# A change to a kernel

A Trainium2 kernel in raw Bass. Each change is traced through the code before it is run; then its result is given, and at the end why.

## The inputs

From the reference program:

~~~python
D_MODEL = 1024
BATCH = 1
SEQ = 256
DEPTH = 1
MOBA_HEAD_DIM = 64
MOBA_HEADS = (D_MODEL // 2) // MOBA_HEAD_DIM
MOBA_WIDTH = MOBA_HEADS * MOBA_HEAD_DIM
MOBA_BLOCK = 256
MOBA_TOPK = 3
Q_BLOCK = 128
GLA_HEADS = 4
GLA_VAL_DIM = (D_MODEL // 2) // GLA_HEADS
GLA_KEY_DIM = GLA_VAL_DIM // 2
GLA_VWIDTH = GLA_HEADS * GLA_VAL_DIM
GLA_KWIDTH = GLA_HEADS * GLA_KEY_DIM
GLA_GATE_RANK = 16
GLA_GATE_TAU = 16.0
GLA_CHUNK = 64
MIX_WIDTH = MOBA_WIDTH + GLA_VWIDTH
IN_COLS = 3 * MOBA_WIDTH + 2 * GLA_KWIDTH + 2 * GLA_VWIDTH + GLA_GATE_RANK
D_FF = 256 * ((8 * D_MODEL // 3 + 255) // 256)
CONV_WIDTH = 3
ROPE_THETA = 10000.0
EPS = 1e-6
CHUNK = 64
D_FF_2 = 2816
FFN_RES_WEIGHT = 0.5
ADA_SUBLAYERS = 3
ADA_WIDTH = ADA_SUBLAYERS * 3 * D_MODEL
MLA_HEADS = 8
MLA_Q_RANK = 256
MLA_KV_RANK = 128
MLA_NOPE = 64
MLA_ROPE = 32
MLA_V = 64
CA_HEADS = 8
CA_HEAD_DIM = 64
CA_LEFT_CHUNKS = 8
CA_BAND = CA_LEFT_CHUNKS + 1
MAX_REL_DIST = 256
CA_WIDTH = CA_HEADS * CA_HEAD_DIM
def setup_inputs(seed=0):
    out = dict(first_inputs(seed))
    for name, value in second_inputs(seed + 1).items():
        if name != "x":
            out[name + "_2"] = value
    return out
def setup_inputs(seed=0):
    import zlib
    import numpy as np
    out = dict(_drawn_inputs(seed))
    spreads = {}
    factors = {'attn_norm_g': 2.708,
     'b_gate': 3.076,
     'gla_norm_g': 6.217,
     'ffn_norm_g': 3.948,
     'conv_b': 3.994,
     'final_norm_g': 2.769,
     'mla_q_norm_2': 8.0,
     'mla_kv_norm_2': 3.218,
     'rel_bias_2': 4.312,
     'ffn2_norm_2': 3.782}
    for name, (base, spread) in spreads.items():
        noise = np.random.default_rng([zlib.crc32(name.encode()), seed]).standard_normal(out[name].shape)
        drawn = base * np.exp(spread * noise) if base else spread * noise
        out[name] = __import__('jax').numpy.asarray(drawn.astype(out[name].dtype))
    for name, factor in factors.items():
        out[name] = (out[name] * factor).astype(out[name].dtype)
    return out
~~~

## The kernel

This version passes the check below. Parts that the changes do not touch are left out, as marked.

~~~python
from contextlib import ExitStack
import numpy as np
import concourse.bass as bass
from concourse import mybir
P = 128
D = 1024
S = 256
KC = D // P
DFF = 2816
FT = DFF // P
HALF = 1024
NSLOT = 4
# ... lines 13 to 17 left out
LEVELS = 7
# ... lines 19 to 30 left out
C_BR = C_IN2 + 18
# ... lines 32 to 52 left out
def build(nc, w, ada_w, x_in, cols_in, tab_in, gmask_in, glr_in, gup_in, bias_in, c_in, pos_in, out):
# ... lines 54 to 60 left out
    with ExitStack() as ctx:
        sb = lambda name, shape, dt=F32: ctx.enter_context(nc.sbuf_tensor(name, shape, dt))
        sem = lambda name: ctx.enter_context(nc.semaphore(name))
# ... lines 64 to 67 left out
        xn = sb("xn", [P, KC, S])
# ... lines 69 to 76 left out
        ident = sb("ident", [P, P])
# ... lines 78 to 81 left out
        def phase(names, early=()):
            made = {}
            def place(tensors):
                guards = [nc.sbuf_tensor(n, s, d) for n, s, d in tensors]
                for (n, _, _), g in zip(tensors, guards):
                    made[n] = g.__enter__()
                return reversed(guards)
            kept = place(names[:-1])
            for g in place(early):
                g.__exit__(None, None, None)
            for g in place(names[-1:]):
                g.__exit__(None, None, None)
            for g in kept:
                g.__exit__(None, None, None)
            return made
        ffn = phase([("act_hi", [P, FT, S], F32R), ("act_lo", [P, FT, S], F32R), ("cv", [P, 2, 2, S], F32),
                     ("sg", [P, 2, S], F32), ("av", [P, 2, S], F32), ("ada_raw", [P, 4, HALF], F32),
# ... lines 99 to 117 stand in the diff
                   early=[("lat", [P, 3, S], F32), ("latsq", [P, 3, S], F32), ("cqh", [P, 3, S], F32R), ("cql", [P, 3, S], F32R)])
        ps = ctx.enter_context(nc.psum_tensor("ps", [P, 8, 512], F32))
# ... lines 120 to 125 left out
        bank_free = [sem("bank0_free"), sem("bank1_free")]
        pick_ready, mean_ready, consts_ready, pool_zero = sem("pick_ready"), sem("mean_ready"), sem("consts_ready"), sem("pool_zero")
# ... lines 128 to 136 left out
        glr_done, glr_sb, gup_done, z_done, ls_done = map(sem, ("glr_done", "glr_sb", "gup_done", "z_done", "ls_done"))
        rot_done, rope_done = map(sem, ("rot_done", "rope_done"))
        lv_d, lv_e, lv_q, lv_k, lv_full, lv_copied = map(sem, ("lv_d", "lv_e", "lv_q", "lv_k", "lv_full", "lv_copied"))
        go_full, go_sq, go_ss, go_sd, go_rstd, go_spread, gr_silu, go_v, yg_hi, yg_ready = map(
            sem, ("go_full", "go_sq", "go_ss", "go_sd", "go_rstd", "go_spread", "gr_silu", "go_v", "yg_hi", "yg_ready"))
        at_s, at_m, at_e, at_n, at_t, at_p0, at_p1, at_o, at_yh, at_y = map(
            sem, ("at_s", "at_m", "at_e", "at_n", "at_t", "at_p0", "at_p1", "at_o", "at_yh", "at_y"))
        lat_sq, lat_ss, lat_sd, lat_v, lat_hi, lat_ready2, uq_full = map(
            sem, ("lat_sq", "lat_ss", "lat_sd", "lat_v", "lat_hi", "lat_ready2", "uq_full"))
        pe_rot, pe_done, br_used, br_done, mh_ready, ml_ready, bm_ready = map(
            sem, ("pe_rot", "pe_done", "br_used", "br_done", "mh_ready", "ml_ready", "bm_ready"))
# ... lines 148 to 161 left out
        def later(a, l):
            if l >= LEVELS:
                return a
            if len(a.shape) == 2:
                return a.rearrange("p (m two q) -> p m two q", two=2, q=1 << l)[:, :, 1, :]
            return a.rearrange("p h (m two q) -> p h m two q", two=2, q=1 << l)[:, :, :, 1, :]
        def down_out(ft):
            return ps[:, 4 + ft // 2, (ft % 2) * S:(ft % 2) * S + S] if ft < KC - 1 else ps[:, 3, 0:S]
        class Own:
            def __init__(self, eng, s):
                self.eng, self.s, self.n = eng, s, 0
            def mark(self, ins):
                ins.then_inc(self.s, 1)
                self.n += 1
# ... lines 176 to 180 left out
        def evacuated(eng, u):
            eng.wait_ge(bank_free[u % 2], u // 2 + 1)
# ... lines 183 to 202 left out
        def _(pool):
# ... lines 204 to 209 left out
            own.mark(pool.memset(ident[:, :], 0.0))
            own.wait()
# ... lines 212 to 219 stand in the diff
            own.wait()
            for h in range(4):
                pool.memset(b1["g_pick"][32 * h:32 * h + 1, h, :], 1.0).then_inc(pick_ready, 1)
            pool.wait_ge(pick_ready, 4)
            for l in range(LEVELS + 1):
                pool.wait_ge(lv_e, l + 1)
                if l == 0:
# ... lines 227 to 235 stand in the diff
            mod_cols = mod[:, :, :].rearrange("p a b -> p (a b)")
            def move_sum(n, k):
                pool.wait_ge(ada_used, n + 1)
                pool.tensor_copy(mod_cols[:, ds(n, 1)], ada_col[:, k:k + 1]).then_inc(ada_moved, 1)
            def mult_ada(i, k, load=True):
# ... lines 241 to 244 left out
                pool.tensor_tensor(ada_mul[:, k % 2, :], ada_raw[:, k, :], cact[:, :], ALU.mult).then_inc(ada_mult, 1)
# ... lines 246 to 261 left out
            for k in range(2):
                move_sum(NADA - 2 + k, k)
# ... lines 264 to 272 stand in the diff
            ins.then_inc(bm_ready, 1)
        @block.tensor
        def _(pe):
            def three(o, lh, ll, rh, rl, start, stop):
                pe.matmul(o, lh, rh, start=start, stop=False, skip_group_check=True)
                pe.matmul(o, lh, rl, start=False, stop=False, skip_group_check=True)
                return pe.matmul(o, ll, rh, start=False, stop=stop, skip_group_check=True)
            def keep_clock(bank, n):
# ... lines 281 to 288 left out
            def first_two(c, x_wait, between=None):
                u, h = bank_use(c), 2 * c
                if c:
                    for j in range(2):
                        pe.wait_ge(bank_free[(u + j) % 2], (u + j) // 2)
                keep_clock(u % 2, IDLE)
                pe.wait_ge(lo_ready, h + 2)
                for kc in range(4):
                    if kc in [k0 for k0, _ in NEXT]:
                        pe.wait_ge(xl_ready, x_wait + 1 + [k0 for k0, _ in NEXT].index(kc))
# ... lines 299 to 311 left out
            def chunk(c, i=0, tokens_out=False, halves=(0, 1)):
# ... lines 313 to 315 left out
                if halves[0] == 0 and not (isinstance(i, int) and u + 2 * i < 2):
                    pe.wait_ge(bank_free[b], u // 2 + i)
                for half in halves:
                    h = 2 * c + half
                    pe.wait_ge(lo_ready, h + 1 + 4 * i)
                    for k in range(4):
# ... lines 322 to 326 left out
                        for f in range(2):
# ... lines 328 to 331 left out
                            pe.matmul(o, al[:, kc, a], w_hi[:, slot(h), wcol], start=False, stop=False, skip_group_check=True)
                            m = pe.matmul(o, ah[:, kc, a], w_lo[:, slot(h), wcol], start=False, stop=last, skip_group_check=True)
                    m.then_inc(half_used, 1)
            def norm_part(n, j, bank=2, gain=False):
                if not gain:
                    pe.wait_ge(sq_done, len(DONE) * (n - (n > 2)) + j + 1)
                for k in range(DONE[j][0], sum(DONE[j])):
                    m = pe.matmul(ps[:, bank, 0:S], gmean[:, k, :] if gain else mean[:, 0, :], xn[:, k, :],
# ... lines 340 to 365 stand in the diff
                pe.wait_ge(at_p0, g + 1)
                pe.wait_ge(at_p1, g + 1)
# ... lines 368 to 376 stand in the diff
                evacuated(pe, c)
                pe.matmul(ps[:, 2 + c, :], table("perm64", P), b1["qraw"][:, c % 2, :], start=True, stop=True).then_inc(rot_done, 1)
            def level(l):
# ... lines 380 to 397 stand in the diff
                with pe.Fori(0, FT // 2 - 1) as i:
                    for v in range(2):
                        chunk(c0 + 2 + v, i=i)
            def down_half(h, rh, rl, i=0, start=False, ends_att=False):
                pe.wait_ge(lo_ready, h + 1 + 4 * i)
                for ft in range(KC):
                    wc = slice(ft * P, ft * P + P)
                    if ends_att and ft == 4:
                        pe.wait_ge(at_y, 4)
# ... lines 407 to 474 left out
            chunk(7, tokens_out=True, halves=(0,))
# ... lines 476 to 488 stand in the diff
                else:
                    pe.wait_ge(lv_copied, 17)
# ... lines 491 to 499 stand in the diff
                chunk(c, tokens_out=c < 10, halves=(1,))
                if g == 0:
                    evacuated(pe, 7)
                if g == 3:
                    for h in range(4):
                        pe.wait_ge(go_sq, h // 2 + 1)
                        m = pe.matmul(ps[32 * h:32 * h + 32, 2, 0:S], mean[:, 2, 0:32], b1["g_sd"][:, h, :], start=True, stop=True,
                                      skip_group_check=True)
# ... lines 508 to 511 left out
            pe.wait_ge(at_y, 3)
# ... lines 513 to 540 left out
            pe.matmul(ps[:, 3, 0:S], table("perm32", P), b2["kpr"][:, :], start=True, stop=True).then_inc(pe_rot, 1)
# ... lines 542 to 546 left out
            for j in range(5):
                u = bank_use(C_UQ) + j
                pe.wait_ge(bank_free[u % 2], u // 2)
# ... lines 550 to 562 left out
            for j in range(2):
                pe.wait_ge(bank_free[(u + j) % 2], (u + j) // 2)
                a = slice(j * P, j * P + P)
                o = ps[:, (u + j) % 2, :]
                s_ = slot(h + 2)
                pe.matmul(o, b2["cqh"][:, 2, a], w_hi[:, s_, 0:512], start=True, stop=False)
                pe.matmul(o, b2["cql"][:, 2, a], w_hi[:, s_, 0:512], start=False, stop=False)
# ... lines 570 to 578 stand in the diff
                att_o(g, b2["pt2"], b2["v2"] if g < 8 else b2["cav"])
            chunk(C_CAV, tokens_out=True, halves=(0,))
            evacuated(pe, bank_use(C_UQ) + 2)
            pe.wait_ge(pe_done, 1)
            pe.matmul(ps[:, 3, :], table("perm32", P), b2["qpr"][:, :], start=True, stop=True).then_inc(pe_rot, 1)
            chunk(C_CAV, tokens_out=True, halves=(1,))
            chunk(C_CAV + 1, tokens_out=True, halves=(0,))
            pe.wait_ge(pe_done, 2)
# ... lines 587 to 601 left out
            for n in range(4):
                br, c = n // 2, C_BR + n
                if n % 2 == 0:
                    pe.wait_ge(at_y, 8 + 4 * br)
# ... lines 606 to 629 left out
        def _(act):
# ... lines 631 to 653 left out
            def root(n):
                act.wait_ge(ss_done, n + 1)
                f(sd[:, 0, :], ps[:, 2, 0:S], ACT.Sqrt, bias=epsc[:, 0:1]).then_inc(sd_done, 1)
            def norm_hi(m):
                for j, k in enumerate(NEXT):
                    act.wait_ge(xt_ready, len(NEXT) * m + j + 1)
                    f(tiles(xh, k), tiles(xn, k), ACT.Copy).then_inc(xh_ready, 1)
            def norm_mod_hi(m, sub):
                act.wait_ge(mod_ready, 1 if sub == 0 else 2)
                for j, k in enumerate(NEXT):
# ... lines 664 to 669 left out
                    f(tiles(xh, k), tiles(xn, k), ACT.Copy).then_inc(xh_ready, 1)
            def full(c):
                act.wait_ge(half_used, 2 * c + 2 + (c in FIRST))
                return bank_use(c) % 2
            def bank2(b):
                return ps[:, b, :].rearrange("p (a n) -> p a n", a=2)
# ... lines 676 to 679 left out
            def att_exp(g, sm, st):
                act.wait_ge(at_m, g + 1)
                r = sm[:, g % 2, :]
                for j in range(4):
                    a = slice(j * P, j * P + P) if j < 2 else slice(256 + (j - 2) * S, 256 + (j - 2) * S + S)
                    ins = f(r[:, a], r[:, a], ACT.Exp, bias=st[:, g % 2, 0, j:j + 1], accum_out=st[:, g % 2, 1, j:j + 1])
# ... lines 686 to 698 stand in the diff
                own.wait()
                f(b1["E"][:, l % 2, :, :], b1["E"][:, l % 2, :, :], ACT.Exp, scale=-1.0 / 16).then_inc(lv_e, 1)
# ... lines 701 to 721 left out
            def ada_sum(base, n, i=0):
# ... lines 723 to 726 left out
                f(ada_mul[:, n % 2, :], ada_mul[:, n % 2, :], ACT.Copy, accum_out=ada_col[:, n % 2:n % 2 + 1]).then_inc(ada_used, 1)
# ... lines 728 to 768 left out
            act.wait_ge(pool_zero, 1)
            act.wait_ge(glr_done, 1)
            f(b1["glr"][0:16, :], ps[0:16, 3, 0:S], ACT.Copy).then_inc(glr_sb, 1)
# ... lines 772 to 779 stand in the diff
            for ht in range(2):
# ... lines 781 to 791 stand in the diff
                    act.wait_ge(rope_done, c - 3)
                f(b1["qraw"][:, c % 2, :], ps[:, b, :], ACT.Copy).then_inc(bank_free[b], 1)
            def vals(dst, c, cc):
                b = full(c)
                f(dst[:, :, cc * 256:cc * 256 + 256], bank2(b), ACT.Copy).then_inc(bank_free[b], 1)
            def gr_evac(c, cc):
                b = full(c)
                f(b1["gr"][:, 2 * cc:2 * cc + 2, :], bank2(b), ACT.Copy).then_inc(bank_free[b], 1)
# ... lines 800 to 852 left out
            f(sd[:, 1, :], sd[:, 1, :], ACT.Sqrt, bias=epsc[:, 1:2]).then_inc(sd_done, 1)
# ... lines 854 to 865 left out
            f(b2["latsq"][:, 0:2, :], bank2(b), ACT.Square).then_inc(bank_free[b], 1)
# ... lines 867 to 869 left out
            f(b2["kpr"][:, :], ps[:, b, S:2 * S], ACT.Copy).then_inc(bank_free[b], 1)
            hi(C_IN2 + 3)
            b = full(C_IN2 + 2)
            f(b2["caq"][:, 0:2, :], bank2(b), ACT.Copy).then_inc(bank_free[b], 1)
            hi(C_IN2 + 4)
            act.wait_ge(lat_ss, 1)
            f(b2["l_sd"][:, :, :], bank2(2), ACT.Sqrt, bias=epsc[:, 0:1]).then_inc(lat_sd, 1)
            b = full(C_IN2 + 3)
            f(b2["caq"][:, 2:4, :], bank2(b), ACT.Copy).then_inc(bank_free[b], 1)
# ... lines 879 to 890 stand in the diff
                b = (u0 + j) % 2
                if j < 4:
                    act.wait_ge(uq_full, j + 1)
                else:
                    full(C_UQ)
                if j == 0:
                    f(b2["qn"][:, 0:2, :], bank2(b), ACT.Copy).then_inc(bank_free[b], 1)
                    hi(C_UV, halves=(1,))
# ... lines 899 to 905 stand in the diff
                b = (u0 + j) % 2
                if j == 0:
                    act.wait_ge(uq_full, 5)
                else:
                    full(C_UV)
                f(b2["v2"][:, j, :], ps[:, b, :], ACT.Copy).then_inc(bank_free[b], 1)
            hi(C_CAV + 1)
            vals(b2["cav"], C_CAV, 0)
# ... lines 914 to 916 left out
            for c in range(8):
# ... lines 918 to 925 left out
                f(b2["th"][:, 2 * c:2 * c + 2, :], bank2(b), ACT.Tanh, scale=0.5).then_inc(bank_free[b], 1)
            for c in range(4):
                hi(C_BR + c + 1)
            for p in range(4):
                act.wait_ge(br_done, p + 1)
                f(pair(xh, p), pair(xn, p), ACT.Copy).then_inc(mh_ready, 1)
# ... lines 932 to 944 left out
        def _(dve):
# ... lines 946 to 956 left out
            def norm_plain(n, m, gain, nxt):
# ... lines 958 to 960 left out
                for j, (k0, n_) in enumerate(NEXT):
                    for k in range(k0, k0 + n_):
                        ins = v.scalar_tensor_tensor(out=xn[:, k, :], in0=X[:, k, :], scalar=col(gain, k), in1=rstd[:, :], op0=ALU.mult, op1=ALU.mult)
# ... lines 964 to 975 left out
            def norm_in_place(n, gain):
                rstd_of(n)
                for p in range(4):
                    for k in (2 * p, 2 * p + 1):
                        ins = v.scalar_tensor_tensor(out=X[:, k, :], in0=X[:, k, :], scalar=col(gain, k), in1=rstd[:, :], op0=ALU.mult, op1=ALU.mult)
# ... lines 981 to 1004 left out
            def full(c):
                dve.wait_ge(half_used, 2 * c + 2)
                return bank_use(c) % 2
# ... lines 1008 to 1012 left out
            def add_down(n, c_end, gate):
                for j, (k0, n_) in enumerate(DONE):
# ... lines 1015 to 1018 left out
                    for k in range(k0, k0 + n_):
                        src = down_out(k)
                        if gate is not None:
                            ins = v.scalar_tensor_tensor(out=X[:, k, :], in0=src, scalar=mod[:, gate, 16 + k:17 + k], in1=X[:, k, :],
                                                         op0=ALU.mult, op1=ALU.add)
                        elif n_ == 1:
                            ins = v.tensor_tensor(X[:, k, :], src, X[:, k, :], ALU.add)
                    if gate is None and n_ == 2:
                        ins = v.tensor_tensor(tiles(X, (k0, 2)), ps[:, 4 + k0 // 2, :].rearrange("p (a n) -> p a n", a=2), tiles(X, (k0, 2)), ALU.add)
# ... lines 1028 to 1056 left out
            def rope(c):
                evacuated(dve, c)
                rt = b1["rt"]
                if c == 2:
                    dve.wait_ge(tab_landed, 16)
                else:
                    dve.wait_ge(rope_done, c - 2)
                two = lambda ap: ap.rearrange("p (a n) -> p a n", a=2)
                v.tensor_tensor(two(rt[:, 0, :]), two(b1["qraw"][:, c % 2, :]), over(table("cos", S), 2), ALU.mult)
# ... lines 1066 to 1079 stand in the diff
                s = st[:, g % 2, 0, :]
# ... lines 1081 to 1089 stand in the diff
                v.tensor_reduce(s[:, 2:4], s1, AX.X, ALU.max, negate=True).then_inc(at_m, 1)
            def att_norm(g, sm, st):
                r = sm[:, g % 2, :]
                dve.wait_ge(at_e, g + 1)
                own.mark(v.reciprocal(st[:, g % 2, 2, :], st[:, g % 2, 1, :]))
                own.wait()
                for j in range(4):
                    a = slice(j * P, j * P + P) if j < 2 else slice(256 + (j - 2) * S, 256 + (j - 2) * S + S)
                    ins = v.tensor_scalar(r[:, a], r[:, a], st[:, g % 2, 2, j:j + 1], None, ALU.mult)
# ... lines 1099 to 1108 stand in the diff
                if l >= 2:
                    dve.wait_ge(lv_k, l - 1)
# ... lines 1111 to 1113 left out
                E = b1["E"][:, l % 2, :, :].rearrange("p a (m q) -> p (a m) q", q=2 * p)
                ref = G[:, :, p - 1:p].to_broadcast([P, 2 * S // (2 * p), 2 * p])
                v.tensor_tensor(E, G, ref, ALU.subtract).then_inc(lv_d, 1)
            def level_q(l):
                dve.wait_ge(lv_e, l + 1)
                if l >= 2:
                    dve.wait_ge(lv_full, 2 * (l - 1))
                v.tensor_tensor(later(b1["QL"][:, l % 2, :, :], l), later(b1["gq"][:, :, :], l), later(b1["E"][:, l % 2, :, :], l),
# ... lines 1122 to 1136 stand in the diff
                        dst = b1["AT0"][:, :, 0:P] if i == 0 else b1["AT1"][:, :, :]
                        mask = over(b1["gmask"][:, min(l, LEVELS), :], 4)
                        if l < LEVELS:
                            dst, mask = later(dst, l), later(mask, l)
                            src = src.rearrange("p h (m q) -> p h m q", q=1 << l)
                        v.copy_predicated(dst, mask, src).then_inc(lv_copied, 1)
            def up_step(conv, fi, c, j, i=0):
# ... lines 1144 to 1147 left out
                if conv:
                    dve.wait_ge(cv_base, n)
                    src = lambda t2, k: ps[:, b, t2 * S:t2 * S + S - k]
                    tap = lambda t2, k: cols[:, ds(i * 2 + (COL["conv_w"] + 44 * (2 - k) + j + FT * t2), 1)]
                    y = lambda t2, k: cv[:, vv, t2, k:S]
                    for t2 in range(2):
                        v.scalar_tensor_tensor(out=y(t2, 1), in0=src(t2, 1), scalar=tap(t2, 1), in1=y(t2, 1), op0=ALU.mult, op1=ALU.add).then_inc(cv_own, 1)
                    for t2 in range(2):
                        dve.wait_ge(cv_own, 3 * (j + 1) + 6 * i - 2 + t2)
                        ins = v.scalar_tensor_tensor(out=y(t2, 2), in0=src(t2, 2), scalar=tap(t2, 2), in1=y(t2, 2), op0=ALU.mult, op1=ALU.add)
                        ins.then_inc(cv_gate if t2 == 0 else bank_free[b], 1)
                    lo(c + 2, i=i, halves=(0,))
                    dve.wait_ge(bank_free[b], u // 2 + 1 + i)
                    dve.wait_ge(sg_done, n)
                    v.tensor_tensor(av[:, vv, :], sg[:, vv, :], cv[:, vv, 1, :], ALU.mult).then_inc(cv_own, 1)
# ... lines 1163 to 1198 left out
            def ada_mod(s0, n, gate_scale):
                m = mod[:, s0:s0 + n, :].rearrange("p a b -> p (a b)")
                dve.wait_ge(ada_moved, 24 if s0 == 0 else NADA)
                own.mark(v.tensor_tensor(m, m, cols[:, COL["b_ada"] + 24 * s0:COL["b_ada"] + 24 * (s0 + n)], ALU.add))
                own.wait()
                for s in range(s0, s0 + n):
                    g = COL[("f1_g", "mix_g", "f2_g")[s]]
                    own.mark(v.scalar_tensor_tensor(out=modA[:, s, :], in0=mod[:, s, 8:16], scalar=1.0, in1=cols[:, g:g + KC], op0=ALU.add, op1=ALU.mult))
                    if s == 0:
                        own.wait()
                        g = COL["fin1_g"]
                        v.tensor_tensor(modA[:, s, :], modA[:, s, :], cols[:, g:g + KC], ALU.mult)
                    ins = v.tensor_scalar(mod[:, s, 16:24], mod[:, s, 16:24], gate_scale, None, ALU.mult)
                ins.then_inc(mod_ready, 1)
            norm_plain(0, 0, "attn_g", 1)
# ... lines 1214 to 1220 stand in the diff
            for ht in range(2):
                ins = v.tensor_tensor_scan(b1["G"][:, ht, :], b1["E"][:, 1, 0, :], b1["E"][:, 0, ht, :], 0.0, ALU.mult, ALU.add)
            own.mark(ins)
# ... lines 1224 to 1278 left out
            for j in range(2):
                a = b1["og"][:, 2 * j:2 * j + 2, :]
                dve.wait_ge(go_spread, j + 1)
                for h in (2 * j, 2 * j + 1):
                    ins = v.scalar_tensor_tensor(out=b1["og"][:, h, :], in0=b1["og"][:, h, :], scalar=col("gla_g", h),
# ... lines 1284 to 1287 left out
                v.tensor_tensor(a, a, b1["gr"][:, 2 * j:2 * j + 2, :], ALU.mult).then_inc(go_v, 1)
# ... lines 1289 to 1303 left out
            own.mark(v.reciprocal(lsd[:, :, :], lsd[:, :, :]))
            own.wait()
            for j in range(3):
                ins = v.scalar_tensor_tensor(out=lat[:, j, :], in0=lat[:, j, :], scalar=col("q_g", j) if j < 2 else col("kv_g"),
                                             in1=lsd[:, j // 2, :], op0=ALU.mult, op1=ALU.mult)
            ins.then_inc(lat_v, 1)
            lo(C_IN2 + 5)
# ... lines 1311 to 1335 stand in the diff
            dve.wait_ge(pe_rot, 2)
            dve.wait_ge(pe_done, 1)
            two = lambda ap: ap.rearrange("p (a n) -> p a n", a=2)
            own.mark(v.tensor_tensor(two(b2["rt2"][:, :]), two(ps[:, 3, :]), over(sin2[:, :], 2), ALU.mult))
            own.mark(v.tensor_tensor(two(b2["qpr"][:, :]), two(b2["qpr"][:, :]), over(cos2[:, :], 2), ALU.mult))
            own.wait()
            v.tensor_tensor(b2["qpe"][:, :, :], two(b2["qpr"][:, :]), two(b2["rt2"][:, :]), ALU.add).then_inc(pe_done, 1)
# ... lines 1343 to 1363 left out
            def merge_lo(p):
                dve.wait_ge(mh_ready, p + 1)
                v.tensor_tensor(pair(xl, p), pair(xn, p), pair(xh, p).bitcast(F32), ALU.subtract).then_inc(ml_ready, 1)
            for n in range(4):
                c, br, cc = C_BR + n, n // 2, n % 2
                lo(c + 1)
                dve.wait_ge(half_used, 2 * c + 2)
# ... lines 1371 to 1377 stand in the diff
                        v.tensor_tensor(xn[:, k:k + 2, :], xn[:, k:k + 2, :], dst, ALU.add).then_inc(br_done, 1)
                if n == 2:
# ... lines 1380 to 1486 left out
~~~

## The check

Each version is built for the chip and then run in the instruction-level simulator with its race detector on. The run must end, and the outputs must be finite and agree with the reference within bounds. A version can fail by a data race, a semaphore race, a deadlock, NaN or inf, wrong values, a read of memory that it has not written, or a refusal by the build. The simulator fills memory that was never written with NaN and refuses most reads of bytes that still belong to an earlier tile.

## Change 1, to the kernel above

~~~diff
--- before.py
+++ after.py
@@ -99,19 +99,19 @@
                      ("ada_mul", [P, 2, HALF], F32), ("cact", [P, HALF], F32), ("gmean", [P, KC, P], F32), ("gsq", [P, KC], F32),
                      ("ada_col", [P, 2], F32), ("posi", [P, S], I32)])
         act_hi, act_lo, cv, sg, av, ada_raw, ada_mul, cact, gmean, gsq, ada_col, posi = ffn.values()
-        b1 = phase([("qT", [P, 4, S], F32), ("kz", [P, 2, 4, S], F32), ("mv", [P, 2, 512], F32),
-                    ("gv", [P, 2, 512], F32), ("gq", [P, 2, S], F32), ("gkz", [P, 2, 2, S], F32),
+        b1 = phase([("qT", [P, 4, S], F32), ("kT", [P, 4, S], F32), ("mv", [P, 2, 512], F32),
+                    ("gv", [P, 2, 512], F32), ("gq", [P, 2, S], F32), ("gk", [P, 2, S], F32),
                     ("gr", [P, 4, S], F32), ("G", [P, 2, S], F32), ("E", [P, 2, 2, S], F32),
-                    ("QL", [P, 2, 2, S], F32), ("KL", [P, 2, 2, 2, S], F32), ("AT0", [P, 4, S], F32),
+                    ("QL", [P, 2, 2, S], F32), ("KL", [P, 2, 2, S], F32), ("AT0", [P, 4, S], F32),
                     ("AT1", [P, 4, P], F32), ("og", [P, 4, S], F32), ("qraw", [P, 2, 2 * S], F32),
                     ("rt", [P, 2, 2 * S], F32), ("glr", [P, S], F32), ("w_glr", [P, 128], F32),
                     ("w_gup", [P, S], F32), ("gmask", [P, 8, P], I32), ("g_sd", [P, 4, S], F32),
                     ("yh1", [P, 8, S], F32R), ("yl1", [P, 8, S], F32R), ("sm1", [P, 2, 768], F32),
                     ("pt1", [P, 2, 768], F32), ("st1", [P, 2, 3, 4], F32),
                     ("g_rstd", [P, S], F32), ("g_pick", [P, 4, P], F32)])
-        b2 = phase([("qn", [P, 4, S], F32), ("qpe", [P, 2, S], F32), ("nz", [P, 2, 4, S], F32),
-                    ("kpz", [P, 4, S], F32), ("v2", [P, 2, 512], F32), ("caq", [P, 4, S], F32),
-                    ("caz", [P, 2, 4, S], F32), ("cav", [P, 2, 512], F32), ("l_sd", [P, 2, S], F32), ("kpr", [P, S], F32), ("qpr", [P, 2 * S], F32),
+        b2 = phase([("qn", [P, 4, S], F32), ("qpe", [P, 2, S], F32), ("nk", [P, 4, S], F32),
+                    ("kpe", [P, S], F32), ("v2", [P, 2, 512], F32), ("caq", [P, 4, S], F32),
+                    ("cak", [P, 4, S], F32), ("cav", [P, 2, 512], F32), ("l_sd", [P, 2, S], F32), ("kpr", [P, S], F32), ("qpr", [P, 2 * S], F32),
                     ("rt2", [P, 2 * S], F32), ("yh2", [P, 8, S], F32R), ("yl2", [P, 8, S], F32R),
                     ("sm2", [P, 2, 768], F32), ("pt2", [P, 2, 768], F32), ("st2", [P, 2, 3, 4], F32),
                     ("bm", [P, 8, S], F32), ("th", [P, 16, S], F32)],
@@ -212,8 +212,6 @@
             pool.affine_select(out=ident[:, :], in_=ident[:, :], compare_op=ALU.not_equal, fill=1.0, base=0,
                                pattern=[[-1, P]], channel_multiplier=1).then_inc(consts_ready, 1)
             pool.memset(b1["glr"][:, :], 0.0).then_inc(pool_zero, 1)
-            pool.memset(b1["gkz"][:, :, :, :], 0.0).then_inc(pool_zero, 1)
-            pool.memset(b1["kz"][:, :, :, :], 0.0).then_inc(pool_zero, 1)
             pool.memset(b1["AT0"][:, :, :], 0.0).then_inc(pool_zero, 1)
             pool.memset(b1["AT1"][:, :, :], 0.0).then_inc(pool_zero, 1)
             own.mark(pool.memset(b1["g_pick"][:, :, :], 0.0))
@@ -227,9 +225,7 @@
                     evacuated(pool, 1)
                 if l >= 2:
                     pool.wait_ge(lv_full, 2 * (l - 1))
-                for par in range(2):
-                    ins = pool.tensor_tensor(b1["KL"][:, l % 2, par, :, :], b1["gkz"][:, par, :, :], b1["E"][:, l % 2, :, :], ALU.mult)
-                ins.then_inc(lv_k, 1)
+                pool.tensor_tensor(b1["KL"][:, l % 2, :, :], b1["gk"][:, :, :], b1["E"][:, l % 2, :, :], ALU.mult).then_inc(lv_k, 1)
             def load_ada(n, k):
                 src = ada_w[n, :, :] if isinstance(n, int) else ada_w[ds(n, 1), :, :].rearrange("a p n -> (a p) n")
                 pool.dma_start(ada_raw[:, k, :], src).then_inc(ada_landed[k], 16)
@@ -264,9 +260,6 @@
             pool.wait_ge(mod_ready, 2)
             pool.wait_ge(half_used, 2 * C_IN2)
             pool.dma_start(b2["bm"][:, :, :], bias_in).then_inc(bias_landed, 16)
-            pool.memset(b2["nz"][:, :, :, :], 0.0).then_inc(pool_zero, 1)
-            pool.memset(b2["kpz"][:, :, :], 0.0).then_inc(pool_zero, 1)
-            pool.memset(b2["caz"][:, :, :, :], 0.0).then_inc(pool_zero, 1)
             pool.wait_ge(bias_landed, 16)
             for h in range(8):
                 ins = pool.tensor_tensor(b2["bm"][:, h, :], b2["bm"][:, h, :], table("chunked", S), ALU.add)
@@ -340,26 +333,33 @@
                                   start=k == 0, stop=k == KC - 1, skip_group_check=True)
                 if j == len(DONE) - 1:
                     m.then_inc(ss_done, 1)
-            def att_s(g, q, kz, pe_q=None, pe_k=None):
+            def att_s(g, q, kt, pe_q=None, pe_k=None):
                 a = 4 + 2 * (g % 2)
                 if g >= 2:
                     pe.wait_ge(at_y, g - 1)
                 t4 = g % 4
-                for hh in range(2):
-                    h = 2 * t4 + hh
-                    for (o, qs, n) in ((ps[:, a, hh * P:hh * P + P], 0, P), (ps[:, a + 1, hh * S:hh * S + S], P, S)):
-                        m = pe.matmul(o, q[:, t4, qs:qs + P], kz[:, hh, t4, 0:n], start=True, stop=pe_q is None)
-                        if pe_q is not None:
-                            m = pe.matmul(o, pe_q[:, h // 4, qs:qs + P], pe_k[:, h % 4, 0:n], start=False, stop=True)
+                blocks = ((0, 0, P), (P, P, S))
+                for o, qs, n in blocks:
+                    for hh in range(2):
+                        row = slice(64 * hh, 64 * hh + 64)
+                        m = pe.matmul(ps[:, a + hh, o:o + n], q[row, t4, qs:qs + P], kt[row, t4, 0:n], start=o == 0, stop=pe_q is None and o > 0,
+                                      skip_group_check=True)
+                if pe_q is not None:
+                    for o, qs, n in blocks:
+                        for hh in range(2):
+                            h = 2 * t4 + hh
+                            row = slice(32 * (h % 4), 32 * (h % 4) + 32)
+                            m = pe.matmul(ps[:, a + hh, o:o + n], pe_q[row, h // 4, qs:qs + P], pe_k[row, 0:n], start=False, stop=o > 0,
+                                          skip_group_check=True)
                 m.then_inc(at_s, 1)
             def att_t(g, sm):
                 a = 4 + 2 * (g % 2)
                 r = sm[:, g % 2, :]
                 pe.wait_ge(at_n, g + 1)
                 for hh in range(2):
-                    pe.transpose(ps[:, a + 1, hh * S:hh * S + P], r[:, hh * P:hh * P + P], ident[:, :])
-                    pe.transpose(ps[:, a + 1, hh * S + P:hh * S + S], r[:, 256 + hh * S:256 + hh * S + P], ident[:, :])
-                    m = pe.transpose(ps[:, a, hh * P:hh * P + P], r[:, 256 + hh * S + P:256 + hh * S + S], ident[:, :])
+                    pe.transpose(ps[:, a + hh, 0:P], r[:, hh * P:hh * P + P], ident[:, :])
+                    pe.transpose(ps[:, a + hh, P:S], r[:, 256 + hh * S:256 + hh * S + P], ident[:, :])
+                    m = pe.transpose(ps[:, a + hh, S:S + P], r[:, 256 + hh * S + P:256 + hh * S + S], ident[:, :])
                 m.then_inc(at_t, 1)
             def att_o(g, pt, v):
                 a = 4 + 2 * (g % 2)
@@ -368,9 +368,10 @@
                 for hh in range(2):
                     h = 2 * (g % 4) + hh
                     o = slice(64 * hh, 64 * hh + 64)
-                    pe.matmul(ps[o, a, 256:512], v[:, 0, h * 64:h * 64 + 64], pt[:, g % 2, hh * S:hh * S + S],
+                    k0 = hh * (S + P)
+                    pe.matmul(ps[o, a, 0:S], v[:, 0, h * 64:h * 64 + 64], pt[:, g % 2, k0:k0 + S],
                               start=True, stop=False, skip_group_check=True)
-                    m = pe.matmul(ps[o, a, 384:512], v[:, 1, h * 64:h * 64 + 64], pt[:, g % 2, 512 + hh * P:512 + hh * P + P],
+                    m = pe.matmul(ps[o, a, P:S], v[:, 1, h * 64:h * 64 + 64], pt[:, g % 2, k0 + S:k0 + S + P],
                                   start=False, stop=True, skip_group_check=True)
                 m.then_inc(at_o, 1)
             def rot(c):
@@ -380,18 +381,19 @@
                 if l <= LEVELS:
                     pe.wait_ge(lv_q, l + 1)
                     pe.wait_ge(lv_k, l + 1)
-                K = (lambda par, ht, a: b1["KL"][:, l % 2, par, ht, a]) if l <= LEVELS else (lambda par, ht, a: b1["gkz"][:, par, ht, a])
-                Q = (lambda ht, a: later(b1["QL"][:, l % 2, ht, a], l)) if l <= LEVELS else (lambda ht, a: b1["gq"][:, ht, a])
+                K = (lambda row, ht, a: b1["KL"][row, l % 2, ht, a]) if l <= LEVELS else (lambda row, ht, a: b1["gk"][row, ht, a])
+                Q = (lambda row, ht, a: later(b1["QL"][row, l % 2, ht, a], l)) if l <= LEVELS else (lambda row, ht, a: b1["gq"][row, ht, a])
+                rows = (slice(0, 64), slice(64, P))
+                lo_, hi_ = slice(0, P), slice(P, S)
                 w = P // 2 if l < LEVELS else P
-                lo_, hi_ = slice(0, P), slice(P, S)
+                if l:
+                    pe.wait_ge(lv_copied, 2 * l if l <= LEVELS else 2 * LEVELS + 1)
                 for i, (ks, qs) in enumerate([(lo_, hi_)] if l == LEVELS else [(lo_, lo_), (hi_, hi_)]):
-                    n = (2 * l + i if l < LEVELS else 2 * LEVELS + (0 if l == LEVELS else 1 + i))
-                    bank = 2 + i
-                    before = {0: n - 2, 1: n - 2}[i] if l <= LEVELS else (15 - 1 if i == 0 else 13)
-                    if before >= 0:
-                        pe.wait_ge(lv_copied, before + 1)
-                    for h in range(4):
-                        m = pe.matmul(ps[:, bank, h * w:h * w + w], K(h % 2, h // 2, ks), Q(h // 2, qs), start=True, stop=True)
+                    for ht in range(2):
+                        for par in range(2):
+                            o = ht * S + i * w
+                            m = pe.matmul(ps[:, 2 + par, o:o + w], K(rows[par], ht, ks), Q(rows[par], ht, qs), start=True, stop=True,
+                                          skip_group_check=True)
                     m.then_inc(lv_full, 1)
             def ffn_up(f, c0, x_wait):
                 first_two(c0, x_wait)
@@ -476,13 +478,13 @@
             level(3)
             chunk(7, tokens_out=True, halves=(1,))
             pe.wait_ge(rope_done, 4)
-            att_s(0, b1["qT"], b1["kz"])
+            att_s(0, b1["qT"], b1["kT"])
             level(4)
             for g in range(4):
                 c = 8 + g
                 chunk(c, tokens_out=c < 10, halves=(0,))
                 if g < 3:
-                    att_s(g + 1, b1["qT"], b1["kz"])
+                    att_s(g + 1, b1["qT"], b1["kT"])
                 att_t(g, b1["sm1"])
                 if g < 3:
                     level(5 + g)
@@ -491,9 +493,9 @@
                     evacuated(pe, 9)
                     for h in range(4):
                         o = (h % 2) * S
-                        pe.matmul(ps[:, 2 + h // 2, o:o + S], b1["gv"][:, 0, h * P:h * P + P], b1["AT0"][:, h, :],
+                        pe.matmul(ps[:, 2 + h // 2, o:o + S], b1["gv"][:, 0, h * P:h * P + P], b1["AT0"][:, 2 * (h % 2) + h // 2, :],
                                   start=h % 2 == 0, stop=False, skip_group_check=True)
-                        m = pe.matmul(ps[:, 2 + h // 2, o + P:o + S], b1["gv"][:, 1, h * P:h * P + P], b1["AT1"][:, h, :],
+                        m = pe.matmul(ps[:, 2 + h // 2, o + P:o + S], b1["gv"][:, 1, h * P:h * P + P], b1["AT1"][:, 2 * (h % 2) + h // 2, :],
                                       start=False, stop=True, skip_group_check=True)
                         if h % 2:
                             m.then_inc(go_full, 1)
@@ -570,9 +572,9 @@
                 m = pe.matmul(o, b2["cqh"][:, 2, a], w_lo[:, s_, 0:512], start=False, stop=True)
                 m.then_inc(*((uq_full, 1) if j < 1 else (half_used, 2)))
             def mla_s(g):
-                att_s(g, b2["qn"], b2["nz"], b2["qpe"], b2["kpz"])
+                att_s(g, b2["qn"], b2["nk"], b2["qpe"], b2["kpe"])
             def ca_s(g):
-                att_s(g, b2["caq"], b2["caz"])
+                att_s(g, b2["caq"], b2["cak"])
             def s2(g):
                 (mla_s if g < 8 else ca_s)(g)
             def o2(g):
@@ -686,13 +688,11 @@
                 ins.then_inc(at_e, 1)
             def att_pt(g, pt):
                 act.wait_ge(at_t, g + 1)
-                f(pt[:, g % 2, 0:512], ps[:, 5 + 2 * (g % 2), :], ACT.Copy).then_inc(at_p0, 1)
+                a = 4 + 2 * (g % 2)
+                f(pt[:, g % 2, 0:S + P], ps[:, a, 0:S + P], ACT.Copy).then_inc(at_p0, 1)
             def att_yh(g, yh, k):
                 act.wait_ge(at_o, g + 1)
-                f(yh[:, k, :], ps[:, 4 + 2 * (g % 2), 256:512], ACT.Copy).then_inc(at_yh, 1)
-            def padded(dst, k, b):
-                f(dst[0:64, 0, k:k + 2, :], bank2(b)[0:64, :, :], ACT.Copy)
-                return f(dst[64:P, 1, k:k + 2, :], bank2(b)[64:P, :, :], ACT.Copy)
+                f(yh[:, k, :], ps[:, 4 + 2 * (g % 2), 0:S], ACT.Copy).then_inc(at_yh, 1)
             def level_e(l):
                 act.wait_ge(lv_d, l + 1)
                 own.mark(f(b1["E"][:, l % 2, :, :], b1["E"][:, l % 2, :, :], ACT.Abs))
@@ -772,8 +772,7 @@
             hi(2)
             f(b1["gq"][:, :, :], bank2(full(0)), ACT.Copy, scale=0.125).then_inc(bank_free[0], 1)
             hi(3, halves=(0,))
-            act.wait_ge(pool_zero, 2)
-            padded(b1["gkz"], 0, full(1)).then_inc(bank_free[1], 1)
+            f(b1["gk"][:, :, :], bank2(full(1)), ACT.Copy).then_inc(bank_free[1], 1)
             hi(3, halves=(1,))
             act.wait_ge(cols_landed, 16)
             act.wait_ge(gup_done, 1)
@@ -781,11 +780,11 @@
                 ins = f(b1["QL"][:, 0, ht, :], ps[:, 3, ht * S:ht * S + S], ACT.Identity, bias=col("b_gate", ht))
             ins.then_inc(z_done, 1)
             act.wait_ge(z_done, 1)
-            own.mark(f(b1["KL"][:, 0, 0, :, :], b1["QL"][:, 0, :, :], ACT.Abs))
+            own.mark(f(b1["KL"][:, 0, :, :], b1["QL"][:, 0, :, :], ACT.Abs))
             own.wait()
-            own.mark(f(b1["KL"][:, 0, 0, :, :], b1["KL"][:, 0, 0, :, :], ACT.Exp, scale=-1.0))
+            own.mark(f(b1["KL"][:, 0, :, :], b1["KL"][:, 0, :, :], ACT.Exp, scale=-1.0))
             own.wait()
-            f(b1["KL"][:, 0, 1, :, :], b1["KL"][:, 0, 0, :, :], ACT.Ln, bias=1.0).then_inc(ls_done, 1)
+            f(b1["KL"][:, 1, :, :], b1["KL"][:, 0, :, :], ACT.Ln, bias=1.0).then_inc(ls_done, 1)
             def qraw(c):
                 b = full(c)
                 if c >= 4:
@@ -879,12 +878,11 @@
             hi(C_IN2 + 5)
             act.wait_ge(lat_v, 1)
             f(b2["cqh"][:, :, :], b2["lat"][:, :, :], ACT.Copy).then_inc(lat_hi, 1)
-            act.wait_ge(pool_zero, 8)
             b = full(C_IN2 + 4)
-            padded(b2["caz"], 0, b).then_inc(bank_free[b], 1)
+            f(b2["cak"][:, 0:2, :], bank2(b), ACT.Copy).then_inc(bank_free[b], 1)
             hi(C_UQ)
             b = full(C_IN2 + 5)
-            padded(b2["caz"], 2, b).then_inc(bank_free[b], 1)
+            f(b2["cak"][:, 2:4, :], bank2(b), ACT.Copy).then_inc(bank_free[b], 1)
             hi(C_UV, halves=(0,))
             u0 = bank_use(C_UQ)
             for j in (0, 2, 4):
@@ -899,7 +897,7 @@
                 elif j == 2:
                     f(b2["qpr"][:, :], ps[:, b, :], ACT.Copy).then_inc(bank_free[b], 1)
                 else:
-                    padded(b2["nz"], 2, b).then_inc(bank_free[b], 1)
+                    f(b2["nk"][:, 2:4, :], bank2(b), ACT.Copy).then_inc(bank_free[b], 1)
             u0 = bank_use(C_UV)
             for j in range(2):
                 hi(C_CAV, halves=(j,))
@@ -1066,14 +1064,9 @@
                 dve.wait_ge(rot_done, c - 1)
                 own.mark(v.tensor_tensor(two(rt[:, 1, :]), two(ps[:, 2 + c, :]), over(table("sin", S), 2), ALU.mult))
                 own.wait()
-                if c < 4:
-                    v.tensor_tensor(b1["qT"][:, 2 * (c - 2):2 * (c - 1), :], two(rt[:, 0, :]), two(rt[:, 1, :]), ALU.add).then_inc(rope_done, 1)
-                else:
-                    dve.wait_ge(pool_zero, 3)
-                    for par in range(2):
-                        a = slice(64 * par, 64 * par + 64)
-                        ins = v.tensor_tensor(b1["kz"][a, par, 2 * (c - 4):2 * (c - 3), :], two(rt[a, 0, :]), two(rt[a, 1, :]), ALU.add)
-                    ins.then_inc(rope_done, 1)
+                k = 2 * (c % 2)
+                dst = b1["qT"] if c < 4 else b1["kT"]
+                v.tensor_tensor(dst[:, k:k + 2, :], two(rt[:, 0, :]), two(rt[:, 1, :]), ALU.add).then_inc(rope_done, 1)
             def att_mask(g, sm, st, scale, mask):
                 a = 4 + 2 * (g % 2)
                 r = sm[:, g % 2, :]
@@ -1081,9 +1074,9 @@
                 dve.wait_ge(at_s, g + 1)
                 s0 = r[:, 0:256].rearrange("p (a n) -> p a n", a=2)
                 s1 = r[:, 256:768].rearrange("p (a n) -> p a n", a=2)
-                v.scalar_tensor_tensor(out=s0, in0=ps[:, a, 0:256].rearrange("p (a n) -> p a n", a=2), scalar=scale, in1=mask(P, S),
+                v.scalar_tensor_tensor(out=s0, in0=ps[:, a:a + 2, 0:P], scalar=scale, in1=mask(P, S),
                                        op0=ALU.mult, op1=ALU.add)
-                own.mark(v.scalar_tensor_tensor(out=s1, in0=ps[:, a + 1, :].rearrange("p (a n) -> p a n", a=2), scalar=scale, in1=mask(0, S),
+                own.mark(v.scalar_tensor_tensor(out=s1, in0=ps[:, a:a + 2, P:P + S], scalar=scale, in1=mask(0, S),
                                                 op0=ALU.mult, op1=ALU.add))
                 own.wait()
                 v.tensor_reduce(s[:, 0:2], s0, AX.X, ALU.max, negate=True)
@@ -1099,10 +1092,11 @@
                 ins.then_inc(at_n, 1)
             def att_pt(g, pt):
                 dve.wait_ge(at_t, g + 1)
-                v.tensor_copy(pt[:, g % 2, 512:768], ps[:, 4 + 2 * (g % 2), 0:256]).then_inc(at_p1, 1)
+                a = 4 + 2 * (g % 2)
+                v.tensor_copy(pt[:, g % 2, S + P:768], ps[:, a + 1, 0:S + P]).then_inc(at_p1, 1)
             def att_y(g, yh, yl, k):
                 dve.wait_ge(at_yh, g + 1)
-                v.tensor_tensor(yl[:, k, :], ps[:, 4 + 2 * (g % 2), 256:512], yh[:, k, :].bitcast(F32), ALU.subtract).then_inc(at_y, 1)
+                v.tensor_tensor(yl[:, k, :], ps[:, 4 + 2 * (g % 2), 0:S], yh[:, k, :].bitcast(F32), ALU.subtract).then_inc(at_y, 1)
             causal = lambda a, b: over(table("causal", S)[:, a:b], 2)
             chunked = lambda a, b: over(table("chunked", S)[:, a:b], 2)
             def level_d(l):
@@ -1122,15 +1116,15 @@
                                 ALU.mult).then_inc(lv_q, 1)
             def level_copy(l):
                 if l == 0:
-                    dve.wait_ge(pool_zero, 5)
+                    dve.wait_ge(pool_zero, 3)
                     dve.wait_ge(gmask_landed, 16)
                 for i in range(1 if l == LEVELS else 2):
                     n = 2 * l + i if l <= LEVELS else 2 * LEVELS + 1 + i
-                    dve.wait_ge(lv_full, n + 1)
+                    dve.wait_ge(lv_full, 2 * l + 2 if l < LEVELS else 2 * l + 1)
                     if n >= 2:
                         dve.wait_ge(lv_copied, n - 1)
                     w = P // 2 if l < LEVELS else P
-                    src = ps[:, 2 + i, 0:4 * w].rearrange("p (h n) -> p h n", h=4)
+                    src = ps[:, 2:4, :].rearrange("p r (t n) -> p (r t) n", t=2)[:, :, i * w:i * w + w]
                     if l == LEVELS:
                         v.tensor_copy(b1["AT0"][:, :, P:S], src).then_inc(lv_copied, 1)
                     else:
@@ -1214,7 +1208,7 @@
             lo(2)
             lo(3)
             dve.wait_ge(ls_done, 1)
-            own.mark(v.scalar_tensor_tensor(out=b1["E"][:, 0, :, :], in0=b1["QL"][:, 0, :, :], scalar=0.0, in1=b1["KL"][:, 0, 1, :, :],
+            own.mark(v.scalar_tensor_tensor(out=b1["E"][:, 0, :, :], in0=b1["QL"][:, 0, :, :], scalar=0.0, in1=b1["KL"][:, 1, :, :],
                                             op0=ALU.min, op1=ALU.subtract))
             own.mark(v.memset(b1["E"][:, 1, 0, :], 1.0))
             own.wait()
@@ -1311,25 +1305,18 @@
             dve.wait_ge(lat_hi, 1)
             v.tensor_tensor(b2["cql"][:, :, :], lat[:, :, :], b2["cqh"][:, :, :].bitcast(F32), ALU.subtract).then_inc(lat_ready2, 1)
             dve.wait_ge(pe_rot, 1)
-            dve.wait_ge(pool_zero, 8)
             dve.wait_ge(trig_done, 1)
             v.tensor_tensor(b2["rt2"][:, 0:S], b2["kpr"][:, :], cos2[:, :], ALU.mult)
             own.mark(v.tensor_tensor(b2["rt2"][:, S:2 * S], ps[:, 3, 0:S], sin2[:, :], ALU.mult))
             own.wait()
-            for j in range(4):
-                a = slice(32 * j, 32 * j + 32)
-                ins = v.tensor_tensor(b2["kpz"][a, j, :], b2["rt2"][a, 0:S], b2["rt2"][a, S:2 * S], ALU.add)
-            ins.then_inc(pe_done, 1)
+            v.tensor_tensor(b2["kpe"][:, :], b2["rt2"][:, 0:S], b2["rt2"][:, S:2 * S], ALU.add).then_inc(pe_done, 1)
             lo(C_UQ)
             lo(C_UV, halves=(0,))
             b = (bank_use(C_UQ) + 1) % 2
             dve.wait_ge(uq_full, 2)
             v.tensor_copy(b2["qn"][:, 2:4, :], ps[:, b, :].rearrange("p (a n) -> p a n", a=2)).then_inc(bank_free[b], 1)
             dve.wait_ge(uq_full, 4)
-            for par in range(2):
-                a = slice(64 * par, 64 * par + 64)
-                ins = v.tensor_copy(b2["nz"][a, par, 0:2, :], ps[a, b, :].rearrange("p (a n) -> p a n", a=2))
-            ins.then_inc(bank_free[b], 1)
+            v.tensor_copy(b2["nk"][:, 0:2, :], ps[:, b, :].rearrange("p (a n) -> p a n", a=2)).then_inc(bank_free[b], 1)
             lo(C_UV, halves=(1,))
             lo(C_CAV)
             lo(C_CAV + 1)
@@ -1371,7 +1358,7 @@
                 for f2 in range(2):
                     k = 4 * cc + 2 * f2
                     th = b2["th"][:, 8 * br + k:8 * br + k + 2, :]
-                    dst = xn[:, k:k + 2, :] if br == 0 else b2["caz"][:, cc, 2 * f2:2 * f2 + 2, :]
+                    dst = xn[:, k:k + 2, :] if br == 0 else b2[("nk", "cak")[cc]][:, 2 * f2:2 * f2 + 2, :]
                     v.scalar_tensor_tensor(out=dst, in0=th, scalar=1.0, in1=two(ps[:, 2 * (1 - cc) + f2, :]), op0=ALU.add, op1=ALU.mult).then_inc(br_used, 1)
                     if br == 1:
                         dve.wait_ge(br_used, 2 * n + f2 + 1)
~~~

### Trace

1. Hunks in order.
 - Allocation: `kz`, `gkz`, `nz`, `kpz`, `caz` become unpadded `kT`, `gk`, `nk`, `kpe`, `cak`. `KL` loses its parity axis.
 - Pool: five zeroing memsets go, and one KL product replaces two.
 - PE: `att_s` and `level` use 64-row (RoPE 32-row) operands, one bank per head parity; `att_t` goes to bank a+hh and `att_o` to columns 0:S of bank a. AT0/AT1 are read at `2 * (h % 2) + h // 2`.
 - ACT: `att_pt`, `att_yh`, `gk`, `cak`, `nk` evacuations; `padded` goes; the Ln result goes to `KL[:, 1]`.
 - DVE: `rope`, `att_mask`, `att_pt`, `att_y`, `level_copy`, `kpe`, `nk`, branch scratch. Waits on `pool_zero` change.

2. Semaphore `pool_zero`. Increments are now glr 1, AT0 2, AT1 3. ACT's `act.wait_ge(pool_zero, 1)` still means glr. `level_copy(0)` waits 3, which means AT1 is done and, in the visible waits, all three. The former waits for 2, 3 and 8 are gone with their memsets. No printed wait asks for more than 3.

3. Levels, indices. `KL[:, l % 2]` is [P,2,S]. For l=0, PE writes bank 2+par at columns ht*256 + i*64, width 64. The source view merges r (step 512) and t (step 256) into four rows of 256, index 2*par+ht. AT0 therefore holds head h=2*ht+par at row 2*(h%2)+h//2, exactly the index of the go matmuls. For l=7, w=128, i=0: columns 0:128 go to `AT0[:, :, P:S]`. For l=8, i=1: columns 128:256 go to AT1. `gmask` is the same for all heads, so the reordering does not touch it.

4. Levels, counts. `lv_full` gets 2 per level for l=0..6 (14), 1 at l=7 (15), 2 at l=8 (17). DVE waits 2, 4, .., 14, then 15, then 17, so it reads both banks only after PE is out of both. PE waits `lv_copied` 2l: 2 at l=1, 14 at l=7, and 15 at l=8; the copies number 2 per level, then 1, then 2, ending at the 17 awaited before the go matmuls. No cycle: level l awaits only level l-1's copies.

5. Scratch in KL. ACT writes `KL[:, 0]` (abs, exp) and then `KL[:, 1]` (Ln); DVE reads `KL[:, 1]` after `ls_done`. Pool overwrites slot 0 after `lv_e` 1 and slot 1 after `lv_e` 2, both downstream of that DVE read. From l=2 Pool waits `lv_full` 2*(l-1), the completion of level l-2. Slot reuse holds at l=7 (12 = levels 0..5).

6. `att_s` flags. `start=o == 0` clears the bank's bits over all four quadrants (M=128). The second block, columns 128:384, finds clear bits and overwrites. RoPE matmuls with start=False find set bits and add. Each bank holds one head, so the heads cannot clear each other's bits. The group goes 0:128 and 128:384, within 512 columns.

7. Do two row tiles write one bank together? The Trainium skill's PSUM page says different row tiles may not do so at once. hh=0 (rows 0-63) has bank a, hh=1 (rows 64-127) bank a+1, and levels split par likewise. RoPE for odd t4: rows 64-95 write bank a, queued behind the full 64-127 tile, which began after the rows 0-63 write to a. For even t4: rows 32-63 write bank a+1, whose last writer used rows 64-127. That RoPE matmul needs rows 32-63 free, so it starts after the second rows 0-63 matmul of 256 columns and after the RoPE hh=0 issue. The previous a+1 matmul started just behind the former with equal length. There is no semaphore; the TensorE page says matmuls start and complete in program order. No printed line makes the two overlap.

8. Attention contents. `att_mask` reads `ps[:, a:a+2, 0:P]` and `P:P+S`, one PSUM input per instruction, into the unchanged `sm` layout. Transposes fill columns 0:128, 128:256, 256:384 of bank a+hh. ACT copies bank a to pt 0:384, DVE copies bank a+1 to 384:768: different banks, so no collision. `att_o` uses k0 = 0 or 384, and takes the second key block at k0+256. Shapes agree: 256 and 128 columns.

9. Attention ordering. `att_t` waits `at_n`, after DVE has read scores. `att_o` waits `at_p0` and `at_p1` before overwriting bank a at 0:S. ACT reads that, then DVE after `at_yh`; group g+2 waits `at_y` g+1. g=2 waits 1, which is group 0's subtraction. Closed.

10. `rope`: k = 0, 2, 0, 2 for c = 2..5; `qT` for 2, 3 and `kT` for 4, 5. PE waits `rope_done` 4. `kpe` keeps the sum on all 128 partitions, as the four 32-row slices did, and `pe_q[row]`, `pe_k[row]` share a start of 0, 32, 64 or 96, legal tile rows.

11. Removed ordering. Did pool_zero 8 also keep b2 writes behind the ffn phase's users? `cak` now lies at 19456-23552, over act_hi. ACT writes it after `full(C_IN2 + 4)`; PE reads of act_hi precede that chunk in PE order. `nk` comes later still; `kpe` waits `pe_rot` 1, which also follows PE's reads of act_hi. Closed by `half_used`. Branch scratch in `nk`/`cak` follows `pe.wait_ge(at_y, 8 + 4 * br)`, which is 12 for br=1: every score matmul is done.

12. Shifted addresses. ffn's `ada_raw` is 53248-69632 and `ada_mul` runs to 77824. b1's yh1 moves from 78336 to 68096-76288, so it now meets the last 1536 bytes of ada_raw. Could an ada load land while the projection reads yh1? The guard before the loads is in left-out lines. `cact` at 77824 overlapped yh1 before and now overlaps yl1, so users of it already had to outlast the projection; for the loads alone the printed lines cannot say. In b2, bm moves to 63584-71776 and lat to 71776; `pool.wait_ge(mod_ready, 2)`, after `ada_moved` reaches NADA, ends the ada work before bm.

13. Names and space. `padded` has no printed caller left, and all new names are allocated. Space shrinks. `gk` is written whole before Pool's read, through `evacuated(pool, 1)`.

14. Weighing. No certain fault appears: indices, counts and flags agree. The riskiest accesses are the even-t4 RoPE write to bank a+1, closed by in-order matmuls, and the ada_raw/yh1 overlap, whose guard is not printed. A pass is forecast; if it fails, a race from that overlap or the row tiles comes first.

Verdict before the run: it passes the check (chance of passing: 70 in 100).

### Result

The version passed the check. It also gave the right result on a Trainium2 chip.

## Why change 1 passed

A near version failed with a data race:

~~~text
PsumBankConflict: PSUM bank conflict (core 0): DVE READ(ps) and the earlier PE WRITE(ps) both use PSUM bank 2, partitions 0-31, and nothing orders them: the earlier instruction is PE instruction #279 and engine DVE is only synchronized with PE instructions through #276.
Prior Instruction I-623 :  PE Matmult out=[dt.float32@ps_set+1344:[[4096, 128], [1, 64]]] in=[dt.float32@QL_set+385:[[1024, 64], [2, 64]], dt.float32@KL_set+384:[[1024, 64], [1, 128]]] start_tensor_calc=True stop_tensor_calc=True tile_size=(64, 128) tile_position=(0, 0) 
[cut]
~~~

From that version to this one:

~~~diff
--- before.py
+++ after.py
@@ -369,7 +369,8 @@
                     h = 2 * (g % 4) + hh
                     o = slice(64 * hh, 64 * hh + 64)
-                    pe.matmul(ps[o, a, 0:S], v[:, 0, h * 64:h * 64 + 64], pt[:, g % 2, hh * S:hh * S + S],
+                    k0 = hh * (S + P)
+                    pe.matmul(ps[o, a, 0:S], v[:, 0, h * 64:h * 64 + 64], pt[:, g % 2, k0:k0 + S],
                               start=True, stop=False, skip_group_check=True)
-                    m = pe.matmul(ps[o, a, P:S], v[:, 1, h * 64:h * 64 + 64], pt[:, g % 2, 512 + hh * P:512 + hh * P + P],
+                    m = pe.matmul(ps[o, a, P:S], v[:, 1, h * 64:h * 64 + 64], pt[:, g % 2, k0 + S:k0 + S + P],
                                   start=False, stop=True, skip_group_check=True)
                 m.then_inc(at_o, 1)
@@ -689,5 +690,5 @@
                 act.wait_ge(at_t, g + 1)
                 a = 4 + 2 * (g % 2)
-                f(pt[:, g % 2, 0:512].rearrange("p (a n) -> p a n", a=2), ps[:, a:a + 2, 0:S], ACT.Copy).then_inc(at_p0, 1)
+                f(pt[:, g % 2, 0:S + P], ps[:, a, 0:S + P], ACT.Copy).then_inc(at_p0, 1)
             def att_yh(g, yh, k):
                 act.wait_ge(at_o, g + 1)
@@ -1093,5 +1094,5 @@
                 dve.wait_ge(at_t, g + 1)
                 a = 4 + 2 * (g % 2)
-                v.tensor_copy(pt[:, g % 2, 512:768].rearrange("p (a n) -> p a n", a=2), ps[:, a:a + 2, S:S + P]).then_inc(at_p1, 1)
+                v.tensor_copy(pt[:, g % 2, S + P:768], ps[:, a + 1, 0:S + P]).then_inc(at_p1, 1)
             def att_y(g, yh, yl, k):
                 dve.wait_ge(at_yh, g + 1)
@@ -1120,5 +1121,5 @@
                 for i in range(1 if l == LEVELS else 2):
                     n = 2 * l + i if l <= LEVELS else 2 * LEVELS + 1 + i
-                    dve.wait_ge(lv_full, n + 1)
+                    dve.wait_ge(lv_full, 2 * l + 2 if l < LEVELS else 2 * l + 1)
                     if n >= 2:
                         dve.wait_ge(lv_copied, n - 1)
~~~

The easiest place to break was the new level layout. In the old one, pass `i` of `level` wrote only `bank = 2 + i`, so copy `i` and pass `i` shared one bank. Now each pass writes both banks through `ps[:, 2 + par, o:o + w]`, and each copy reads both through `ps[:, 2:4, :]`. A count that covers only pass 0 no longer keeps PE out of the bank being read.

The near version waited `lv_full, n + 1`, which is 1 for level 0's first copy. Its message fits: `ps_set+1344` is bank 2, column 320, so `ht` 1, `i` 1, `par` 0; the `KL_set+384` and `QL_set+385` operands agree with level 0. Pass 0 ends at PE #276, and #279 is the third of pass 1's four matmuls. DVE knew PE only through #276.

This version waits `2 * l + 2 if l < LEVELS else 2 * l + 1`: 2 for level 0, then up to 14, 15 and 17, so both passes are complete. On the other side PE waits `lv_copied` at `2 * l`, or 15 at the last level, before it writes again. The rule comes from the message and from the Trainium skill's PSUM page: two engines may not touch one bank and quadrant together, even at disjoint columns.

The trace in hindsight. Step 4 decided the reported fault: waits 2, 4, .., 14, 15, 17 and the `lv_copied` counts recount correctly. Step 8 covers the repair's other lines, which give ACT bank `a` and DVE bank `a + 1` alone; the message does not report on those.

Step 14 is false in "closed by in-order matmuls": the TensorE page has matmuls of different row groups overlapping while starting and completing in order, so order alone does not keep two row tiles of one tiling mode out of one bank; here the modes differ, 64-row against 32-row. The chip run's right result speaks for the timing met there; other timings are not run.

Step 11 is false in "over act_hi" for all of 19456-23552: act_hi ends at 22528, and the last 1024 bytes lie in act_lo.

Step 12 left out that yh1 also meets ada_mul, 69632-76288. Its guard rests on left-out lines; the simulator's race detector reported nothing there.

To carry over. When a change spreads each matmul pass over PSUM banks that used to belong to one pass each, recount the reader's wait so that it covers every pass that writes any bank it reads, and the writer's wait likewise.
